# A change to a kernel

A Trainium2 kernel in raw Bass. Each change is traced through the code before it is run; then its result is given, and at the end why.

## The inputs

From the reference program:

~~~python
D_MODEL = 1024
BATCH = 1
SEQ = 128
DEPTH = 2
DEC_BATCH = 1
DEC_SEQ = 256
PAST_LEN = 128
GRID_W = 64
HEAD_DIM = 64
A_HEADS = 6
A_WIDTH = A_HEADS * HEAD_DIM
LORA_W = 64
LORA_A = 64
LORA_G = 128
N_DIR = 2
DECAY_SCALE = 0.606531
B_Q_HEADS = 6
B_KV_HEADS = 2
B_WIDTH = B_Q_HEADS * HEAD_DIM
KV_WIDTH = B_KV_HEADS * HEAD_DIM
ROPE_THETA = 10000.0
Q_BLOCK = 128
POOL_WINDOWS = (2, 4, 8, 16)
C_GROUPS = 4
C_GROUP_W = 64
C_WIDTH = C_GROUPS * C_GROUP_W
MIX_WIDTH = A_WIDTH + B_WIDTH + C_WIDTH
IN_SPLITS = (A_WIDTH, A_WIDTH, A_WIDTH, N_DIR * LORA_W, N_DIR * LORA_A, LORA_G,
             B_WIDTH, KV_WIDTH, KV_WIDTH, C_WIDTH)
IN_COLS = sum(IN_SPLITS)
N_GROUPS = 4
EXP_PER_GROUP = 4
N_EXPERTS = N_GROUPS * EXP_PER_GROUP
TOP_K_INNER = 2
D_EXPERT = 256
ALPHA = (2 * DEPTH) ** 0.25
BETA = (8 * DEPTH) ** -0.25
LN_EPS = 1e-5
GN_EPS = 64e-5
QK_EPS = 1e-6
kernel_name = "hybrid_rwkv7_gqa_pool_hmoe_diffusion_step"
F32 = jnp.float32
~~~

The reference program's inputs, by name, type and shape:

~~~text
x_prompt: float32 [1, 128, 1024]
x_sample: float32 [1, 256, 1024]
state_rwkv: float32 [1, 2, 2, 6, 64, 64]
cache_k: float32 [1, 2, 128, 2, 64]
cache_v: float32 [1, 2, 128, 2, 64]
c: float32 [1, 1024]
c_ctx: float32 [1024]
w_in: float32 [2, 1024, 2432]
w_out: float32 [2, 1024, 1024]
w_mod: float32 [2, 1024, 6144]
b_mod: float32 [2, 6144]
ln1_g: float32 [2, 1024]
ln1_b: float32 [2, 1024]
ln2_g: float32 [2, 1024]
ln2_b: float32 [2, 1024]
rw_w0: float32 [2, 2, 384]
rw_w2: float32 [2, 2, 64, 384]
rw_a0: float32 [2, 2, 384]
rw_a2: float32 [2, 2, 64, 384]
rw_g2: float32 [2, 128, 384]
rw_kk: float32 [2, 384]
rw_ka: float32 [2, 384]
rw_rk: float32 [2, 6, 64]
rw_gn_g: float32 [2, 384]
rw_gn_b: float32 [2, 384]
q_norm: float32 [2, 64]
k_norm: float32 [2, 64]
pool_w: float32 [2, 4, 64, 64]
pool_scale: float32 [2, 256]
rt_grp_w: float32 [2, 1024, 4]
rt_grp_b: float32 [2, 4]
rt_exp_w: float32 [2, 1024, 16]
rt_exp_b: float32 [2, 16]
moe_w1: float32 [2, 16, 1024, 256]
moe_w3: float32 [2, 16, 1024, 256]
moe_w2: float32 [2, 16, 256, 1024]
~~~

## The kernel

This version passes the check below. Parts that the changes do not touch are left out, as marked.

~~~python
from contextlib import ExitStack
import numpy as np
import concourse.bass as bass
from concourse import mybir
ALU = mybir.AluOpType
ACT = mybir.ActivationFunctionType
AX = mybir.AxisListType
F32 = mybir.dt.float32
U8 = mybir.dt.uint8
BF16 = mybir.dt.bfloat16
P = 128
DEPTH = 2
# ... lines 13 to 15 left out
T = SEQ + DEC
NT = T // P
GRID_W = 64
HD = 64
AH = 6
NJ = AH // 2
KVH = 2
GRP = 3
# ... lines 24 to 31 left out
LEVELS = 6
C = 64
# ... lines 34 to 57 left out
ORDER = [("mod", 0, i) for i in range(MOD_FIRST)]
# ... lines 59 to 72 left out
    slot_of, prev_of, last, turn, over = [], [], [-1] * (RING + EXTRA), 0, 0
    for n, (kind, _, _) in enumerate(ORDER):
        if kind in ("mod", "in", "out"):
            slot, turn = min(range(RING), key=lambda i: last[i] + USED_LATE.get(ORDER[last[i]], 0) if last[i] >= 0 else i - RING), 0
        elif kind in ("over13", "over2"):
# ... lines 78 to 82 left out
        last[slot] = n
# ... lines 84 to 92 left out
    kind, _, i = item
# ... lines 94 to 108 left out
def constants():
    f = np.float32
    ident = np.eye(P, dtype=f)
# ... lines 112 to 129 left out
        tt = np.arange(length)
# ... lines 131 to 138 left out
    s, tt = np.arange(P)[:, None], np.arange(P)[None, :]
# ... lines 140 to 144 left out
        same = s2 // (2 * b) == t2 // (2 * b)
# ... lines 146 to 148 left out
    before = np.stack([s2 < t2, s2 > t2], 1).astype(f)
    upto = np.stack([s2 <= t2, s2 >= t2], 1).astype(f)
    half_masks = np.stack([upto, upto, before], 2)
    half_ident = np.tile(np.eye(C, dtype=f), (2, 1))
# ... lines 153 to 159 left out
def build(nc, a, out):
    y_prompt, y_sample, new_state, new_k, new_v = out
    with ExitStack() as ctx:
        def sb(name, shape, dt=F32):
            return ctx.enter_context(nc.sbuf_tensor(name, shape, dt))
        def sem(name):
            return ctx.enter_context(nc.semaphore(name))
        psum = ctx.enter_context(nc.psum_tensor("bank", [P, 8, 512], F32))
        bank = [psum[:, i, :] for i in range(8)]
        n_mats = a["mats"].shape[1]
        cst = sb("cst", [P, n_mats])
        at = [0]
# ... lines 172 to 174 left out
        ident, head_ones, rot = const(P), const(P), const(P)
# ... lines 176 to 179 left out
        half_masks = const(2 * 3 * C).rearrange("p (d m n) -> p d m n", d=2, m=3)
        half_ident = const(C)
        token = const(NT)
        lev = sb("lev", [P, LEVELS, 4, C], U8)
# ... lines 184 to 191 left out
        mixed = u
# ... lines 193 to 200 left out
        plan = sb("plan", [1, 1 + OVERS], mybir.dt.int32)
        row_in = sb("row_in", [P, PASSES], mybir.dt.int32)
        row_out = sb("row_out", [P, PASSES], mybir.dt.int32)
        u_rows = nc.dram_tensor("u_rows", [T, D], F32).ap()
# ... lines 205 to 212 stand in the diff
        route_b = sb("route_b", [1, 20])
        ctx_k = sb("ctx_k", [P, P])
        ctx_v = sb("ctx_v", [P, P])
        state_nat = sb("state_nat", [P, NJ, P])
# ... lines 217 to 219 left out
        def view(*shape):
            n = int(np.prod(shape))
            v = region[:, off[0]:off[0] + n]
            off[0] += n
            assert off[0] <= REGION, off[0]
            if len(shape) == 2:
                v = v.rearrange("p (a b) -> p a b", a=shape[0])
            if len(shape) == 3:
                v = v.rearrange("p (a b c) -> p a b c", a=shape[0], b=shape[1])
            return v
        r_t = view(NJ, T)
        kk_t = view(NJ, T)
        v_t = view(NJ, T)
        kd_t = view(2, NJ, T)
        b_t = view(2, NJ, T)
# ... lines 235 to 239 left out
        y_tok = y_t.rearrange("p j n -> p (j n)").rearrange("p (t n) -> p t n", t=NT)
# ... lines 241 to 246 left out
        xx_m = view(NJ, 4, C)
        at_m = view(NJ, 4, C)
        ut_m = view(NJ, 2 * 4, C)
        be_kd = view(2, NJ, 2 * P)
        r_al = view(2 * 2, NJ, 2 * P)
        tok_m = view(2, NJ, 2 * P)
# ... lines 253 to 259 stand in the diff
        s_sum = view(NJ, 2, C)
# ... lines 261 to 324 left out
        rows = view(DEPTH, P)
# ... lines 326 to 343 left out
        tok_mm, a_mm, t_mm, x_mm, msc_mm, lv_mm = (sem("tok_mm"), sem("a_mm"), sem("t_mm"), sem("x_mm"),
                                                   sem("msc_mm"), sem("lv_mm"))
        ry_mm, sa_mm, st_mm, yo_mm = sem("ry_mm"), sem("sa_mm"), sem("st_mm"), sem("yo_mm")
# ... lines 347 to 352 left out
        over_mm, un_mm = sem("over_mm"), sem("un_mm")
# ... lines 354 to 360 stand in the diff
        g1_in, n1_in, g2_in, n2_in = sem("g1_in"), sem("n1_in"), sem("g2_in"), sem("n2_in")
# ... lines 362 to 372 left out
        scaled_up, at_up, x_up, si_up = sem("scaled_up"), sem("at_up"), sem("x_up"), sem("si_up")
        msc_up, rs_up, s_up, y_up = sem("msc_up"), sem("rs_up"), sem("s_up"), sem("y_up")
# ... lines 375 to 381 left out
        x_init = sem("x_init")
        def tiles(s):
            return ((0, 0), (1, 2), (2, 1))[s]
        def tc(t):
            return slice(t * P, (t + 1) * P)
# ... lines 387 to 407 left out
        def rows64(p):
            return slice(p * C, (p + 1) * C)
        def parity(hh, d):
            return hh if d == 0 else 1 - hh
        def chunk(n, d):
            s, hh = divmod(n, 2)
            return 2 * tiles(s)[d] + parity(hh, d)
        def step(l, n, j):
            return NJ * (6 * l + n) + j + 1
        def inner_step(l, n, j):
            return NJ * (5 * l + n - 1) + j + 1
        def lev_step(l, s, k, j):
# ... lines 420 to 425 stand in the diff
            kind, l, i = ORDER[n]
            if kind == "mod":
                return mod_mm, N_MOD * l + i + 1
            if kind == "in":
# ... lines 430 to 447 left out
        def row(eng, at_row, n, src, cols=P, to=0, done=None):
# ... lines 449 to 452 left out
        def _(sp):
            def item(n, first_expert=None):
                kind, l, i = ORDER[n]
# ... lines 456 to 467 left out
                def halves(dst, src):
# ... lines 469 to 474 left out
                elif kind == "in" and i == 2:
# ... lines 476 to 478 left out
                    for hq in range(GRP * KVH):
                        to = P * (hq % GRP) + HD * (hq // GRP)
# ... lines 481 to 544 left out
        def _(pool):
# ... lines 546 to 578 left out
            for l in range(DEPTH):
# ... lines 580 to 588 left out
                if l == 0:
                    pool.wait_ge(score_mm, 1)
                    pool.dma_start(y_rows.rearrange("(a p) n -> a p n", p=P),
# ... lines 592 to 602 stand in the diff
                                       g_sb.rearrange("p (k n) -> p k n", k=4)).then_inc(g_out, 16)
                pool.wait_ge(so_cp, l + 1)
# ... lines 605 to 608 left out
                pool.wait_ge(exp_up, 6 * (3 * l + 3))
                pool.wait_ge(g_out, 16 * (l + 1))
                pool.dma_start(rows_a, g_rows[0:2].unsqueeze(0).broadcast_to([P, 2, D])).then_inc(g1_in, 16)
                pool.wait_ge(proj_mm, NT * HALVES * l + 1)
                for k, name in enumerate(("ln1_g", "ln1_b")):
                    pool.dma_start(rows_b[:, k, :], a[name][l:l + 1].broadcast_to([P, D])).then_inc(n1_in, 16)
# ... lines 615 to 657 left out
        def _(pe):
# ... lines 659 to 662 left out
            def attention(l):
                def scores(u):
# ... lines 665 to 672 left out
                    for to, keys, at in spans:
                        for g in range(KVH):
                            rows = slice(g * HD, (g + 1) * HD)
# ... lines 676 to 725 left out
            def pooling_out(l):
                for c in range(2):
                    pe.wait_ge(pool_cp, 2 * l + c + 1)
                    for g in range(2):
                        rows_g = slice(g * HD, (g + 1) * HD)
                        last = pe.matmul(pool_bank(c)[rows_g, 0:T], pool_w[rows_g, c, :], pool_d[rows_g, c, :],
                                         start=True, stop=True)
                    last.then_inc(poolw_mm, 1)
# ... lines 734 to 755 stand in the diff
                        last = pe.transpose(bank[6][:, tc(j)], state_nat[:, j, :], ident)
                    last.then_inc(si_mm, 1)
# ... lines 758 to 773 stand in the diff
                        pe.wait_ge(scaled_up, 2 * n + 2)
                        pe.wait_ge(tok_cp, 4 * (n + 1))
                    else:
                        pe.wait_ge(msc_up, NJ * n + j)
                    for d in range(2):
                        for e in range(2):
                            for p in range(2):
                                pe.matmul(bank[6 + e][rows64(p), 3 * d * C:(3 * d + 1) * C],
                                          of(2, j, d, p)[rows64(e)], of(0, j, d, p)[rows64(e)], start=True, stop=True)
                        for e in range(2):
                            for p in range(2):
                                last = pe.matmul(bank[6 + e][rows64(p), (3 * d + 1) * C:(3 * d + 3) * C].rearrange("p (m n) -> p m n", m=2),
# ... lines 786 to 810 stand in the diff
                    pe.wait_ge(t_cp, lev_step(l, s, k, j))
# ... lines 812 to 818 left out
                for k in range(1, LEVELS):
                    first_product(k, 0)
                    if k > 1:
                        second_product(k - 1, NJ - 1)
# ... lines 823 to 828 stand in the diff
                    if 2 <= k < 2 + NJ:
                        masked(k - 2)
                second_product(LEVELS - 1, NJ - 1)
# ... lines 832 to 851 stand in the diff
                        if sub == 2:
                            pe.wait_ge(si_up, l + 1)
# ... lines 854 to 861 stand in the diff
                                    last = pe.matmul(bank[2 * j + e][rows64(parity(hh, d)), m * C:(m + 1) * C],
                                                     of(1 - m, j, d, parity(hh, d))[rows64(e)], s_t[rows64(e), j, d, :],
                                                     start=True, stop=True)
                        last.then_inc(ry_mm, 1)
# ... lines 866 to 872 stand in the diff
                            pe.wait_ge(x_up, lev_step(l, s, LEVELS - 1, j))
# ... lines 874 to 882 stand in the diff
                        if sub < 5:
                            for m in range(2):
                                for d in range(2):
                                    for e in range(2):
                                        rows = rows64(parity(hh, d))
                                        of_e = slice(j * P + e * C, j * P + (e + 1) * C)
                                        rhs = v_tok[rows, tiles(s)[d], of_e] if m == 0 else sa_s[rows, j, e * C:(e + 1) * C]
# ... lines 890 to 907 stand in the diff
# ... lines 908 to 921 left out
            def mod_turn(l, i, lo=0, dst=bank[7]):
# ... lines 923 to 926 left out
                pe.transpose(dst[:, lo:lo + P], mod_row[:, :], ident).then_inc(modt_mm, 1)
# ... lines 928 to 951 left out
            for l in range(DEPTH):
# ... lines 953 to 1105 left out
                    rwkv_step(l, s)
# ... lines 1107 to 1112 stand in the diff
                    w = item_in("out", l, half).rearrange("p (c n) -> p c n", c=KT)
                    for c in cs:
                        last = pe.matmul(proj_bank(t, half)[:, :], mixed[:, c, tc(t)], w[:, c, :], start=(c == NJ),
# ... lines 1116 to 1118 left out
                pe.wait_ge(y_up, step(l, 5, NJ - 1))
# ... lines 1120 to 1128 left out
                def project_tile(t, half):
                    project(t, half, ([] if t == 0 else others) + list(range(NJ))).then_inc(proj_mm, 1)
# ... lines 1131 to 1138 left out
                def token_rows(t):
                    for half in range(HALVES):
                        for q in range(4):
                            last = pe.transpose(bank[2 * t + half][:, tc(q)], u[:, 4 * half + q, tc(t)], ident)
                        last.then_inc(utok_mm, 1)
                for half in range(HALVES):
                    project_tile(0, half)
                for half in range(HALVES):
# ... lines 1147 to 1158 stand in the diff
                keep_running(bank[6], 3)
# ... lines 1160 to 1184 left out
                def hidden(p):
                    n = ROUNDS * l + p
                    of = {}
# ... lines 1188 to 1205 left out
                def down(p):
                    n = ROUNDS * l + p
                    of = {}
# ... lines 1209 to 1299 left out
        def _(act):
            def copy(dst, src):
                return act.activation(dst, src, ACT.Copy)
# ... lines 1303 to 1416 left out
            def attention(l):
                def width(u):
                    return P if u < GRP else T
                def exps(u):
                    act.wait_ge(max_up, NP * l + u + 1)
                    if u >= 2:
                        act.wait_ge(pt_mm, NP * l + u - 1)
                    for g in range(KVH):
                        act.activation(prob[u % 2][:, g, 0:width(u)], bank[score_bank(u) + g][:, 0:width(u)], ACT.Exp,
                                       bias=stat[:, 0, 2 * u + g:2 * u + g + 1], scale=HD ** -0.5,
                                       accum_out=stat[:, 1, 2 * u + g:2 * u + g + 1]).then_inc(prob_up, 1)
                def turned(u):
# ... lines 1429 to 1431 left out
                    for g in range(KVH):
                        copy(prob_t[u % 2][:, g, 0:width(u)], bank[6 + g][:, 0:width(u)]).then_inc(pt_cp, 1)
# ... lines 1434 to 1444 left out
                for c in range(2):
                    act.wait_ge(pool_mm, 2 * l + c + 1)
# ... lines 1447 to 1453 stand in the diff
                    with_t, sign = (((1, -1), (0, -1), (1, 1)), ((0, 1), (1, 1), (0, -1)))[d][kind]
                    act.activation(dst[:, :, tc(d)].rearrange("p j (c n) -> p j c n", c=2), runs[:, :, :, with_t:with_t + C], ACT.Exp,
                                   scale=sign * DECAY).then_inc(exp_up, 1)
# ... lines 1457 to 1460 left out
            def group_square(l, t):
                act.wait_ge(gn_c, NT * l + t + 1)
                act.activation(gn_q[:, t, :], y_tok[:, t, :], ACT.Square).then_inc(gn_sq, 1)
            def rwkv_step(l, s):
# ... lines 1465 to 1468 left out
                if s == 1:
# ... lines 1470 to 1472 left out
                    copy(state_out[:, :, :].rearrange("p j n -> p (j n)"), bank[7][:, 0:T]).then_inc(so_cp, 1)
                def tok(g):
                    w = 4 if g % 2 == 0 else 2
# ... lines 1476 to 1483 stand in the diff
                        if l + 1 < DEPTH and j == 1 and k >= 2:
                            mod_turned(l + 1, 4 * s + k - 2, 2 * P, bank[3])
# ... lines 1486 to 1506 stand in the diff
                for hh in range(2):
                    for j in range(NJ):
                        act.wait_ge(sa_mm, step(l, 2 * s + hh, j))
                        copy(sa_s[:, j, :], bank[2 * j][:, 4 * C:6 * C]).then_inc(sa_cp, 1)
# ... lines 1511 to 1522 left out
            for l in range(DEPTH):
                front(l)
                attention(l)
                for c in range(2):
                    act.wait_ge(poolw_mm, 2 * l + c + 1)
                    act.activation(mixed[:, 2 * NJ + c, :], pool_bank(c)[:, 0:T], ACT.Copy,
                                   scale=par[:, l, PSC + c:PSC + c + 1]).then_inc(poolw_cp, 1)
                act.wait_ge(gt_mm, l + 1)
                copy(g_sb, bank[4][0:KT, :]).then_inc(gt_cp, 1)
                act.wait_ge(rates_up, 2 * NJ * (l + 1))
                act.activation(edge, centre, ACT.Exp, scale=-DECAY).then_inc(edge_up, 1)
# ... lines 1534 to 1622 left out
        def _(dve):
            steps = [0]
            def mark(ins):
                steps[0] += 1
                ins.then_inc(vec_step, 1)
                return steps[0]
            def after(n=None):
                dve.wait_ge(vec_step, steps[0] if n is None else n)
            def link(ins):
                mark(ins)
                after()
# ... lines 1634 to 1746 left out
            def decays(l, d, j):
# ... lines 1748 to 1756 left out
                tt(run[:, lo:lo + NC, :], run[:, lo:lo + NC, :],
                   centre[:, lo:lo + NC].unsqueeze(2).broadcast_to([P, NC, C + 1]), ALU.subtract).then_inc(rates_up, 1)
# ... lines 1759 to 1767 left out
            def attention(l):
                def maxima(u):
                    w = P if u < GRP else T
                    at = slice(2 * u, 2 * u + 2)
# ... lines 1772 to 1774 left out
                    ts(stat[:, 0, at], stat[:, 2, at], HD ** -0.5, None, ALU.mult).then_inc(max_up, 1)
                def normal(u):
                    w = P if u < GRP else T
                    at = slice(2 * u, 2 * u + 2)
# ... lines 1779 to 1784 left out
                for u in range(NP + 1):
                    if u < NP:
# ... lines 1787 to 1807 stand in the diff
                c0, c1 = chunk(n, 0), chunk(n, 1) - 1
                return pairs[:, 5 * j + c0:15 + 5 * j + c1 + 1:15 + c1 - c0]
            def wide_pair(v):
                return v.unsqueeze(2).broadcast_to([P, 2, C])
            def group_norm_mean(l, t):
                y = y_tok[:, t, :].rearrange("p (h n) -> p h n", h=AH)
                link(dve.tensor_reduce(gn_mu[:, t, :], y, AX.X, ALU.add))
                stt(y, gn_mu[:, t, :].unsqueeze(2).broadcast_to([P, AH, HD]), -1.0 / HD, y, ALU.mult, ALU.add).then_inc(gn_c, 1)
# ... lines 1816 to 1819 left out
            def group_norm_scale(l, t):
# ... lines 1821 to 1823 left out
                tt(y, y, gn_var[:, t, :].unsqueeze(2).broadcast_to([P, AH, HD]), ALU.mult).then_inc(gn_up, 1)
# ... lines 1825 to 1840 stand in the diff
                    link(tt(pairs.rearrange("p (i c) -> p i c", c=NC - 1), edges[:, :, 0:NC - 1], edges[:, :, 1:NC], ALU.mult))
                if s == 1:
# ... lines 1843 to 1846 left out
                    last.then_inc(si_up, 1)
                for k in range(1, LEVELS):
                    if 3 <= k < 3 + NJ:
                        unmask(l, s, k - 3)
                    if s == 1 and k == 2:
                        dve.wait_ge(y_up, step(l, 1, NJ - 1))
# ... lines 1853 to 1916 stand in the diff
                for t in range(1, NT):
# ... lines 1918 to 1927 left out
                for j in range(NJ):
                    after(first_step + j + 1)
                    dve.wait_ge(g_mm, NJ * l + j + 1)
                    tt(mixed[:, j, :], y_f[:, j, :], bank[3 + j][:, 0:T], ALU.mult).then_inc(mixa_up, 1)
# ... lines 1932 to 2185 left out
~~~

## The check

Each version is built for the chip and then run in the instruction-level simulator with its race detector on. The run must end, and the outputs must be finite and agree with the reference within bounds. A version can fail by a data race, a semaphore race, a deadlock, NaN or inf, wrong values, a read of memory that it has not written, or a refusal by the build. The simulator fills memory that was never written with NaN and refuses most reads of bytes that still belong to an earlier tile. The race detector takes semaphore waits and drains, with what follows from them, as order. Queue order serves between TensorE's matmuls and transposes, except in the row-tile case below; on another engine it does not order a compute instruction's write after an earlier compute instruction's read, whatever the distance. It also counts as data races, when nothing orders them, two engines on one PSUM bank and 32-partition quadrant, reads included; two matmuls from different row tiles of one tiling mode into one bank and quadrant; and two Pool instructions in which different Q7 cores both read or both write the same 16 partitions, the cores being counted from each operand's start partition. A wait on an engine's compute instruction covers its earlier compute instructions. Most reads of SBUF or PSUM bytes last written under another tensor's name are refused, padding included.

## Change 1, to the kernel above

~~~diff
--- before.py
+++ after.py
@@ -205,8 +205,9 @@
         y_rows = nc.dram_tensor("y_rows", [2 * T, D], F32).ap()
         g_rows = nc.dram_tensor("g_rows", [4, D], F32).ap()
         one_less_ka = sb("one_less_ka", [P, NJ])
-        lora_w2 = sb("lora_w2", [P, NJ * P])
-        lora_a2 = sb("lora_a2", [P, NJ * P])
+        lora_wa = sb("lora_wa", [P, 2 * NJ * P])
+        lora_w2, lora_a2 = lora_wa[:, 0:NJ * P], lora_wa[:, NJ * P:2 * NJ * P]
+        xx_b = lora_wa[:, :].rearrange("p (j q n) -> p j q n", j=NJ, q=4)
         lora_g2 = sb("lora_g2", [P, NJ * P])
         pool_w = sb("pool_w", [P, 2, HD])
         route_w = sb("route_w", [P, KT, 20])
@@ -253,7 +254,8 @@
         masked_m = view(NJ, 2 * 2 * 3, C)
         lv_m = view(NJ, 2 * 2 * 2, C)
         g_sb = region[0:KT, off[0] - NJ * 8 * C:off[0] - NJ * 8 * C + 4 * P]
-        rs_m = view(NJ, 2 * 2, C)
+        be_b = view(NJ, 2 * P)
+        kd_b = mixed[:, 0:2, :].rearrange("p a b -> p (a b)").rearrange("p (j n) -> p j n", j=NJ)
         sa_s = view(NJ, P)
         s_t = view(NJ, 2, C)
         s_end = view(NJ, 2, C)
@@ -354,7 +356,7 @@
         head_cp, cond_up, front_cp = sem("head_cp"), sem("cond_up"), sem("front_cp")
         kh_cp, ckt_cp, prob_up, pt_cp, o_cp = sem("kh_cp"), sem("ckt_cp"), sem("prob_up"), sem("pt_cp"), sem("o_cp")
         pool_cp, poolw_cp = sem("pool_cp"), sem("poolw_cp")
-        edge_up, exp_up, tok_cp, t_cp = sem("edge_up"), sem("exp_up"), sem("tok_cp"), sem("t_cp")
+        edge_up, exp_up, tok_cp, t_cp, at_cp = sem("edge_up"), sem("exp_up"), sem("tok_cp"), sem("t_cp"), sem("at_cp")
         lv_cp, sa_cp, so_cp = sem("lv_cp"), sem("sa_cp"), sem("so_cp")
         gn_rt, gn_sq, ln_rt = sem("gn_rt"), sem("gn_sq"), sem("ln_rt")
         gt_cp, g_out = sem("gt_cp"), sem("g_out")
@@ -420,6 +422,22 @@
             return NJ * ((LEVELS - 1) * (3 * l + s) + k - 1) + j + 1
         def kinds_of(s):
             return r_al[:, 2 * (s % 2):2 * (s % 2) + 2]
+        def inverse_of(s):
+            return (xx_m, xx_b)[s % 2]
+        def be_of(s):
+            return (be_kd[:, 0], be_b)[s % 2]
+        def kd_of(s):
+            return (be_kd[:, 1], kd_b)[s % 2]
+        def fresh_pairs(j, which):
+            return psum[:, 2 * j:2 * j + 2, 2 * which * C:2 * (which + 1) * C].rearrange("p e (d n) -> p d e n", d=2)
+        def value_bank(j):
+            return bank[6 + j % 2]
+        def yo_place(j, d):
+            return (bank[6], bank[7], bank[4 + d])[j][:, 6 * C:8 * C]
+        def yo_step(l, n, j):
+            return (2 * 6 + 1) * l + 2 * n + j + 1
+        def y_order(l, n, j):
+            return NJ * (6 * l + n) + (2, 3, 1)[j]
         def quads(ap):
             return ap.rearrange("p (m e) n -> p m e n", e=2)
         def used(n):
@@ -592,11 +610,11 @@
                                    a["zeros"].unsqueeze(0).broadcast_to([2 * NT, P, D])).then_inc(y_zero, 16)
                 for s in range(3):
                     for j in range(NJ):
-                        if s == 0:
+                        if s < 2:
                             pool.wait_ge(bonus_in, NJ * (l + 1))
                         else:
-                            pool.wait_ge(sa_mm, step(l, 2 * s - 1, j))
-                        pool.tensor_copy(xx_m[:, j], half_ident.unsqueeze(1).broadcast_to([P, 4, C])).then_inc(x_init, 1)
+                            pool.wait_ge(sa_mm, step(l, 1, j))
+                        pool.tensor_copy(inverse_of(s)[:, j], half_ident.unsqueeze(1).broadcast_to([P, 4, C])).then_inc(x_init, 1)
                     if s == 0:
                         pool.wait_ge(gt_cp, l + 1)
                         pool.dma_start(g_rows.rearrange("k (c p) -> c k p", p=P),
@@ -734,22 +752,25 @@
             def rwkv_step(l, s):
                 n = l * 3 + s
                 ra = kinds_of(s)
-                def of(kind, j, d, p):
-                    return (ra[:, 0], ra[:, 1], be_kd[:, 0], be_kd[:, 1])[kind][:, j, d * P + p * C:d * P + (p + 1) * C]
-                if s == 0:
-                    pe.wait_ge(poolw_cp, 2 * (l + 1))
-                pe.wait_ge(scaled_up, 2 * n + 1)
-                for j in range(NJ):
-                    if s > 0:
-                        pe.wait_ge(s_up, NJ * 5 * l + NJ * (2 * s - 1) + j + 1)
+                def of(kind, j, d, p, of_step=s):
+                    ra = kinds_of(of_step)
+                    return (ra[:, 0], ra[:, 1], be_of(of_step), kd_of(of_step))[kind][:, j, d * P + p * C:d * P + (p + 1) * C]
+                def removals(of_step, j):
+                    pe.wait_ge(scaled_up, 2 * (l * 3 + of_step) + 1)
+                    if of_step > 0:
+                        pe.wait_ge(x_up, lev_step(l, s, LEVELS - 1, j))
                     for which, (lhs, rhs) in enumerate(((1, 2), (2, 1))):
                         for d in range(2):
                             for e in range(2):
                                 for p in range(2):
                                     last = pe.matmul(bank[2 * j + e][rows64(p), (2 * which + d) * C:(2 * which + d + 1) * C],
-                                                     of(lhs, j, d, p)[rows64(e)], of(rhs, j, d, p)[rows64(e)],
+                                                     of(lhs, j, d, p, of_step)[rows64(e)], of(rhs, j, d, p, of_step)[rows64(e)],
                                                      start=True, stop=True)
                     last.then_inc(a_mm, 1)
+                if s == 0:
+                    pe.wait_ge(poolw_cp, 2 * (l + 1))
+                    for j in range(NJ):
+                        removals(0, j)
                 if s == 1:
                     pe.wait_ge(y_up, step(l, 1, NJ - 1))
                     for j in range(NJ):
@@ -758,16 +779,16 @@
                     for j in range(NJ):
                         last = pe.transpose(bank[7][:, tc(j)], s_end[:, j].rearrange("p d n -> p (d n)"), ident)
                     last.then_inc(so_mm, 1)
-                    pe.wait_ge(si_up, l + 1)
-                    pe.wait_ge(so_cp, l + 1)
                 elif s == 2:
                     pe.wait_ge(y_up, step(l, 3, NJ - 1))
                 def tok(g):
                     if g >= 2:
                         pe.wait_ge(tok_cp, 4 * n + g - 1)
+                    elif s == 1:
+                        pe.wait_ge(si_up if g == 0 else so_cp, l + 1)
                     for q in range(4 if g % 2 == 0 else 2):
                         jd = 4 * (g % 2) + q
-                        last = pe.transpose(bank[6 + g % 2][:, tc(q)], be_kd[:, g // 2, jd // 2, tc(jd % 2)], ident)
+                        last = pe.transpose(bank[6 + g % 2][:, tc(q)], (be_of, kd_of)[g // 2](s)[:, jd // 2, tc(jd % 2)], ident)
                     last.then_inc(tok_mm, 1)
                 def masked(j):
                     if j == 0:
@@ -786,25 +807,26 @@
                                                  of(3, j, d, p)[rows64(e)],
                                                  ra[rows64(e), :, j, d * P + p * C:d * P + (p + 1) * C], start=True, stop=True)
                     last.then_inc(msc_mm, 1)
-                tok(0)
-                tok(1)
+                xx = inverse_of(s)
                 def first_product(k, j):
                     if k == 1:
-                        pe.wait_ge(at_up, NJ * (n + 1))
+                        pe.wait_ge(at_up, NJ * n + j + 1)
+                        if s > 0:
+                            pe.wait_ge(s_up, NJ * 5 * l + NJ * (2 * s - 1) + j + 1)
                     else:
                         pe.wait_ge(x_up, lev_step(l, s, k - 1, j))
                     for d in range(2):
                         for e in range(2):
                             for p in range(2):
                                 pe.matmul(bank[2 * j + p][rows64(e), d * C:(d + 1) * C],
-                                          at_m[rows64(p), j, 2 * d + e, :], xx_m[rows64(p), j, 2 * d + e, :],
+                                          at_m[rows64(p), j, 2 * d + e, :], xx[rows64(p), j, 2 * d + e, :],
                                           start=True, stop=True)
                     if l + 1 < DEPTH and j == 1 and k >= 2:
                         mod_turn(l + 1, 4 * s + k - 2, 2 * P, bank[3])
                     if l + 1 < DEPTH and j == 2 and k <= 4:
                         mod_rows(l + 1, 4 * s + k - 1, bank[5][:, tc(2)])
                     for d in range(2):
-                        last = pe.transpose(bank[2 * j + d][:, tc(1)], xx_m[:, j, 2 * d:2 * d + 2, :].rearrange("p e n -> p (e n)"),
+                        last = pe.transpose(bank[2 * j + d][:, tc(1)], xx[:, j, 2 * d:2 * d + 2, :].rearrange("p e n -> p (e n)"),
                                             ident)
                     last.then_inc(t_mm, 1)
                 def second_product(k, j):
@@ -823,6 +845,9 @@
                     for j in range(1, NJ):
                         first_product(k, j)
                         second_product(k, j - 1)
+                        if k == 1 and j == 1:
+                            tok(0)
+                            tok(1)
                     if k == 1:
                         tok(2)
                         tok(3)
@@ -832,20 +857,23 @@
                 if l + 1 < DEPTH:
                     pe.wait_ge(modt_cp, N_MOD * (l + 1) + 4 * (s + 1))
                 def values(j):
-                    pe.wait_ge(msc_up, NJ * n + j + 1)
-                    pe.wait_ge(x_up, lev_step(l, s, LEVELS - 1, min(j + 1, NJ - 1)))
+                    pe.wait_ge(msc_up, NJ * (n + 1))
+                    if j == 2:
+                        pe.wait_ge(lv_cp, NJ * n + 1)
                     for hh in range(2):
                         for e in range(2):
                             for m, which in enumerate((2, 1)):
                                 for d in range(2):
                                     rows = rows64(parity(hh, d))
                                     at = ((2 * hh + e) * 2 + m) * C
-                                    last = pe.matmul(bank[3 + j][rows, at:at + C], masked_m[rows, j, 6 * e + 3 * d + which, :],
+                                    last = pe.matmul(value_bank(j)[rows, at:at + C], masked_m[rows, j, 6 * e + 3 * d + which, :],
                                                      v_tok[rows, tiles(s)[d], j * P + e * C:j * P + (e + 1) * C],
                                                      start=True, stop=True)
                     last.then_inc(lv_mm, 1)
                 for j in range(NJ):
                     values(j)
+                    if s < 2:
+                        removals(s + 1, j)
                 for hh in range(2):
                     sub = 2 * s + hh
                     def read(j):
@@ -854,8 +882,11 @@
                         else:
                             pe.wait_ge(s_up, NJ * 5 * l + NJ * (sub - 1) + j + 1)
                         if hh == 0:
-                            pe.wait_ge(x_up, lev_step(l, s, LEVELS - 1, min(2 * j + 1, NJ - 1)))
-                            pe.wait_ge(lv_cp, NJ * n + min(2 * j, NJ))
+                            pe.wait_ge(x_up, lev_step(l, s, LEVELS - 1, j))
+                            if s < 2:
+                                pe.wait_ge(at_up, NJ * (n + 1) + j + 1)
+                        if j == 2 and sub != 2:
+                            pe.wait_ge(y_up, y_order(l, sub - 1, 2))
                         for m in range(2):
                             for e in range(2):
                                 for d in range(2):
@@ -866,7 +897,7 @@
                     def solve(j):
                         if sub == 0:
                             pe.wait_ge(lv_cp, NJ * n + NJ)
-                            pe.wait_ge(x_up, lev_step(l, s, LEVELS - 1, NJ - 1))
+                            pe.wait_ge(at_up, NJ * (n + 1) + j + 1)
                         else:
                             pe.wait_ge(rs_up, inner_step(l, sub, j))
                         if hh == 0:
@@ -874,9 +905,8 @@
                         for e in range(2):
                             for d in range(2):
                                 rows = rows64(parity(hh, d))
-                                rhs = lv_m[rows, j, 4 * hh + 2 * e, :] if sub == 0 else rs_m[rows, j, 2 * e, :]
-                                last = pe.matmul(bank[2 * j][rows, (4 + e) * C:(5 + e) * C],
-                                                 xx_m[rows, j, 2 * d + e, :], rhs, start=True, stop=True)
+                                last = pe.matmul(bank[2 * j][rows, (4 + e) * C:(5 + e) * C], xx[rows, j, 2 * d + e, :],
+                                                 lv_m[rows, j, 4 * hh + 2 * e, :], start=True, stop=True)
                         last.then_inc(sa_mm, 1)
                     def outputs(j):
                         pe.wait_ge(sa_cp, step(l, sub, j))
@@ -890,18 +920,23 @@
                                         last = pe.matmul(bank[2 * j + d][rows64(e), 2 * C:3 * C],
                                                          tok_m[rows, 1 - m, j, d * P + e * C:d * P + (e + 1) * C], rhs,
                                                          start=(m == 0), stop=(m == 1))
-                            last.then_inc(st_mm, 1)
-                        if j == 2:
-                            pe.wait_ge(y_up, step(l, sub, 0))
-                        elif hh == 1:
-                            pe.wait_ge(y_up, step(l, sub - 1, j if j == 1 else 2))
+                            if j < 2:
+                                last.then_inc(st_mm, 1)
+                        if j < 2:
+                            if hh == 0:
+                                pe.wait_ge(lv_cp, NJ * (n + 1))
+                            else:
+                                pe.wait_ge(y_up, y_order(l, sub - 1, j))
                         for e in range(2):
                             for d in range(2):
                                 rows = rows64(parity(hh, d))
-                                last = pe.matmul(bank[6 + j % 2][rows, e * C:(e + 1) * C],
+                                last = pe.matmul(yo_place(j, d)[rows, e * C:(e + 1) * C],
                                                  masked_m[rows, j, 6 * e + 3 * d, :], sa_s[rows, j, e * C:(e + 1) * C],
                                                  start=True, stop=True)
-                        last.then_inc(yo_mm, 1)
+                        if j == 2 and sub < 5:
+                            last.then_inc(st_mm, 1)
+                        else:
+                            last.then_inc(yo_mm, 1)
                     if sub > 0:
                         for j in range(NJ):
                             read(j)
@@ -1107,6 +1142,8 @@
                 for j in range(NJ):
                     if j == 0:
                         pe.wait_ge(rs_up, inner_step(l, 5, NJ - 1))
+                    if j == 1:
+                        pe.wait_ge(y_up, y_order(l, 5, 2))
                     pe.matmul(bank[3 + j][:, 0:T], lora_g2[:, tc(j)], lo_g, start=True, stop=True).then_inc(g_mm, 1)
                 pe.wait_ge(poolw_cp, 2 * (l + 1))
                 def project(t, half, cs):
@@ -1147,12 +1184,12 @@
                     project_tile(1, half)
                 turn_tile(2 * l + 1, 0)
                 project_tile(2, 0)
-                project_tile(2, 1)
                 turn_tile(2 * l + 1, 1)
                 route_logits(0)
+                project_tile(2, 1)
                 route_logits(1)
+                token_rows(0)
                 turn_tile(2 * l + 1, 2)
-                token_rows(0)
                 token_rows(1)
                 route_logits(2)
                 token_rows(2)
@@ -1447,7 +1484,7 @@
                     copy(pool_d[:, c, :], pool_bank(c)[:, 0:T]).then_inc(pool_cp, 1)
                 heads(2)
             def exps(s, kind):
-                dst = be_kd[:, 0] if kind == 2 else kinds_of(s)[:, kind]
+                dst = be_of(s) if kind == 2 else kinds_of(s)[:, kind]
                 for d in range(2):
                     t = tiles(s)[d]
                     runs = run[:, 18 * d:18 * d + 18, :].rearrange("p (j c) n -> p j c n", j=NJ)[:, :, 2 * t:2 * t + 2, :]
@@ -1476,8 +1513,12 @@
                     act.wait_ge(tok_mm, 4 * n + g + 1)
                     copy(tok_m[:, g // 2].rearrange("p j n -> p (j n)")[:, 512 * (g % 2):512 * (g % 2) + w * P],
                          bank[6 + g % 2][:, 0:w * P]).then_inc(tok_cp, 1)
-                tok(0)
-                tok(1)
+                def removals_in(of_step, j):
+                    act.wait_ge(a_mm, NJ * (l * 3 + of_step) + j + 1)
+                    act.activation(quads(at_m[:, j]), fresh_pairs(j, 0), ACT.Copy).then_inc(at_cp, 1)
+                if s == 0:
+                    for j in range(NJ):
+                        removals_in(0, j)
                 for k in range(1, LEVELS):
                     for j in range(NJ):
                         act.wait_ge(t_mm, lev_step(l, s, k, j))
@@ -1486,21 +1527,23 @@
                         if l + 1 < DEPTH and j == 2 and k <= 4:
                             mod_rows(l + 1, 4 * s + k - 1, bank[5][:, tc(2)])
                         copy(ut_m[:, j].rearrange("p (b q) n -> p b (q n)", b=2), psum[:, 2 * j:2 * j + 2, 0:4 * C]).then_inc(t_cp, 1)
+                        if k == 1 and j == 1:
+                            tok(0)
+                            tok(1)
                     if k == 1:
                         tok(2)
                         tok(3)
-                    if s < 2 and k == LEVELS - 1:
-                        act.wait_ge(msc_mm, NJ * (n + 1))
-                        exps(s + 1, 2)
-                        exps(s + 1, 1)
-                        exps(s + 1, 0)
+                    if s < 2 and k <= 3:
+                        exps(s + 1, 3 - k)
                 for j in range(NJ):
                     act.wait_ge(lv_mm, NJ * n + j + 1)
                     if s == 0 and j == 0:
                         act.wait_ge(g_out, 16 * (l + 1))
-                    if s == 1 and j == 0:
-                        act.wait_ge(y_up, step(l, 0, NJ - 1))
-                    copy(lv_m[:, j].rearrange("p q n -> p (q n)"), bank[3 + j][:, :]).then_inc(lv_cp, 1)
+                    if s > 0 and j == 0:
+                        act.wait_ge(y_up, step(l, 2 * s - 1, NJ - 1))
+                    copy(lv_m[:, j].rearrange("p q n -> p (q n)"), value_bank(j)[:, :]).then_inc(lv_cp, 1)
+                    if s < 2:
+                        removals_in(s + 1, j)
                 if s == 1:
                     group_square(l, 0)
                     group_sqrt(l, 0)
@@ -1787,21 +1830,25 @@
                         maxima(u)
                     if u >= 1:
                         normal(u - 1)
-            def scaled(l, s):
+            def scaled(l, s, part):
                 n = l * 3 + s
                 ra = kinds_of(s)
-                dve.wait_ge(exp_up, 6 * n + 4)
-                for d in range(2):
-                    t = tiles(s)[d]
-                    mark(tt(be_kd[:, 1, :, tc(d)], be_kd[:, 0, :, tc(d)], kd_t[:, d, :, tc(t)], ALU.mult))
-                    tt(be_kd[:, 0, :, tc(d)], be_kd[:, 0, :, tc(d)], b_t[:, d, :, tc(t)], ALU.mult)
-                    last = stt(ra[:, 1, :, tc(d)], kk_t[:, :, tc(t)], -1.0, ra[:, 1, :, tc(d)], ALU.mult, ALU.mult)
-                last.then_inc(scaled_up, 1)
-                dve.wait_ge(exp_up, 6 * (n + 1))
-                for d in range(2):
-                    part = ra[:, 0, :, tc(d)]
-                    last = tt(part, part, r_t[:, :, tc(tiles(s)[d])], ALU.mult)
-                last.then_inc(scaled_up, 1)
+                if part < 2:
+                    dve.wait_ge(exp_up, 6 * n + 4)
+                    t = tiles(s)[part]
+                    mark(tt(kd_of(s)[:, :, tc(part)], be_of(s)[:, :, tc(part)], kd_t[:, part, :, tc(t)], ALU.mult))
+                    mark(tt(be_of(s)[:, :, tc(part)], be_of(s)[:, :, tc(part)], b_t[:, part, :, tc(t)], ALU.mult))
+                    last = stt(ra[:, 1, :, tc(part)], kk_t[:, :, tc(t)], -1.0, ra[:, 1, :, tc(part)], ALU.mult, ALU.mult)
+                    if part == 0:
+                        mark(last)
+                    else:
+                        last.then_inc(scaled_up, 1)
+                else:
+                    dve.wait_ge(exp_up, 6 * (n + 1))
+                    for d in range(2):
+                        of_r = ra[:, 0, :, tc(d)]
+                        last = tt(of_r, of_r, r_t[:, :, tc(tiles(s)[d])], ALU.mult)
+                    last.then_inc(scaled_up, 1)
             def end_of(n, j):
                 return edge[:, 18 * 0 + 6 * j + chunk(n, 0):18 + 6 * j + chunk(n, 1) + 1:18 + chunk(n, 1) - chunk(n, 0)]
             def next_of(n, j):
@@ -1825,16 +1872,17 @@
             def rwkv_step(l, s):
                 n = l * 3 + s
                 if s == 0:
-                    scaled(l, s)
-                for j in range(NJ):
-                    dve.wait_ge(x_init, NJ * n + j + 1)
-                    dve.wait_ge(a_mm, NJ * n + j + 1)
-                    for e in range(2):
-                        b = bank[2 * j + e]
-                        dve.copy_predicated(quads(xx_m[:, j])[:, :, e, :], lev[:, 0, 2:4, :],
-                                            b[:, 2 * C:4 * C].rearrange("p (d n) -> p d n", d=2))
-                        last = dve.tensor_copy(quads(at_m[:, j])[:, :, e, :], b[:, 0:2 * C].rearrange("p (d n) -> p d n", d=2))
-                    last.then_inc(at_up, 1)
+                    for part in range(3):
+                        scaled(l, s, part)
+                def removals_in(of_step, j):
+                    m = NJ * (l * 3 + of_step) + j + 1
+                    dve.wait_ge(x_init, m)
+                    dve.wait_ge(at_cp, m)
+                    dve.copy_predicated(quads(inverse_of(of_step)[:, j]), lev[:, 0, 2:4, :].unsqueeze(2).broadcast_to([P, 2, 2, C]),
+                                        fresh_pairs(j, 1)).then_inc(at_up, 1)
+                if s == 0:
+                    for j in range(NJ):
+                        removals_in(0, j)
                 if s == 0:
                     dve.wait_ge(edge_up, l + 1)
                     edges = edge.rearrange("p (i c) -> p i c", c=NC)
@@ -1853,64 +1901,95 @@
                         group_norm_mean(l, 0)
                     for j in range(NJ):
                         dve.wait_ge(x_mm, lev_step(l, s, k, j))
-                        dve.copy_predicated(quads(xx_m[:, j]), lev[:, k, 2:4, :].unsqueeze(2).broadcast_to([P, 2, 2, C]),
+                        dve.copy_predicated(quads(inverse_of(s)[:, j]), lev[:, k, 2:4, :].unsqueeze(2).broadcast_to([P, 2, 2, C]),
                                             psum[:, 2 * j:2 * j + 2, 0:2 * C].rearrange("p e (d n) -> p d e n", d=2)).then_inc(x_up, 1)
+                    if s < 2 and k >= 3:
+                        scaled(l, s + 1, k - 3)
                 if s < 2:
-                    scaled(l, s + 1)
+                    for j in range(NJ):
+                        removals_in(s + 1, j)
                 if s == 1:
                     group_norm_var(l, 0)
                     group_norm_scale(l, 0)
-                for hh in range(2):
+                def solved_for(hh):
                     sub = 2 * s + hh
+                    for j in range(NJ):
+                        dve.wait_ge(ry_mm, inner_step(l, sub, j))
+                        dve.wait_ge(lv_cp, NJ * n + j + 1)
+                        rest = lv_m[:, j, 4 * hh:4 * hh + 4, :].rearrange("p (e m) n -> p e (m n)", e=2)
+                        tt(rest, psum[:, 2 * j:2 * j + 2, 0:2 * C], rest, ALU.add).then_inc(rs_up, 1)
+                def states(hh):
+                    sub = 2 * s + hh
+                    for j in range(NJ):
+                        dve.wait_ge(st_mm, NJ * 5 * l + NJ * sub + j + 1)
+                        fresh = psum[:, 2 * j:2 * j + 2, 2 * C:3 * C]
+                        to = s_end if sub == 1 else s_t
+                        times = end_of(sub, j) if sub == 1 else next_of(sub, j)
+                        if sub == 0:
+                            tt(to[:, j], fresh, wide_pair(times), ALU.mult).then_inc(s_up, 1)
+                        else:
+                            link(tt(s_sum[:, j], fresh, s_t[:, j], ALU.add))
+                            tt(to[:, j], s_sum[:, j], wide_pair(times), ALU.mult).then_inc(s_up, 1)
+                def result(hh, j):
+                    sub = 2 * s + hh
+                    rest = lv_m[:, j, 4 * hh:4 * hh + 4, :].rearrange("p (e m) n -> p e m n", e=2)[:, :, 1, :]
                     if sub > 0:
-                        for j in range(NJ):
-                            dve.wait_ge(ry_mm, inner_step(l, sub, j))
-                            dve.wait_ge(lv_cp, NJ * n + j + 1)
-                            dve.wait_ge(y_up, step(l, sub - 1, j))
-                            after()
-                            tt(rs_m[:, j].rearrange("p (e m) n -> p e (m n)", e=2), psum[:, 2 * j:2 * j + 2, 0:2 * C],
-                               lv_m[:, j, 4 * hh:4 * hh + 4, :].rearrange("p (e m) n -> p e (m n)", e=2),
-                               ALU.add).then_inc(rs_up, 1)
-                    if sub < 5:
-                        for j in range(NJ):
-                            dve.wait_ge(st_mm, NJ * 5 * l + NJ * sub + j + 1)
-                            fresh = psum[:, 2 * j:2 * j + 2, 2 * C:3 * C]
-                            to = s_end if sub == 1 else s_t
-                            times = end_of(sub, j) if sub == 1 else next_of(sub, j)
-                            if sub == 0:
-                                tt(to[:, j], fresh, wide_pair(times), ALU.mult).then_inc(s_up, 1)
-                            else:
-                                link(tt(s_sum[:, j], fresh, s_t[:, j], ALU.add))
-                                tt(to[:, j], s_sum[:, j], wide_pair(times), ALU.mult).then_inc(s_up, 1)
-                    for j in range(NJ):
-                        dve.wait_ge(yo_mm, step(l, sub, j))
-                        fresh = bank[6 + j % 2][:, 0:2 * C].rearrange("p (e n) -> p e n", e=2)
-                        rest = lv_m[:, j, 4 * hh:4 * hh + 4, :] if sub == 0 else rs_m[:, j]
-                        rest = rest.rearrange("p (e m) n -> p e m n", e=2)[:, :, 1, :]
-                        if sub > 0:
-                            dve.wait_ge(rs_up, inner_step(l, sub, j))
-                        def part(d):
-                            rows = slice(0, P) if s == 0 else rows64(parity(hh, d))
-                            return rows, y_tok[rows, tiles(s)[d], tc(j)].rearrange("p (e n) -> p e n", e=2)
-                        if sub in (0, 2, 3):
-                            for d in range(1 if s == 0 else 2):
-                                rows, dst = part(d)
-                                last = tt(dst, fresh[rows], rest[rows], ALU.add)
-                            last.then_inc(y_up, 1)
-                        else:
-                            tt(rest, fresh, rest, ALU.add).then_inc(y_up, 1)
-                            dve.wait_ge(y_up, step(l, sub, j))
-                            for d in range(1 if s == 0 else 2):
-                                rows, dst = part(d)
-                                mark(tt(dst, dst, rest[rows], ALU.add))
+                        dve.wait_ge(rs_up, inner_step(l, sub, j))
+                    if j == 2 and sub < 5:
+                        dve.wait_ge(st_mm, NJ * 5 * l + NJ * (sub + 1))
+                    halves = range(1 if s == 0 and j < 2 else 2)
+                    def part(d):
+                        rows = rows64(parity(hh, d)) if len(halves) == 2 else slice(0, P)
+                        return (rows, y_tok[rows, tiles(s)[d], tc(j)].rearrange("p (e n) -> p e n", e=2),
+                                yo_place(j, d)[rows].rearrange("p (e n) -> p e n", e=2))
+                    if sub in (0, 2, 3):
+                        if j < 2:
+                            dve.wait_ge(yo_mm, yo_step(l, sub, j))
+                        for d in halves:
+                            rows, dst, fresh = part(d)
+                            last = tt(dst, fresh, rest[rows], ALU.add)
+                        last.then_inc(y_up, 1)
+                    elif s == 0:
+                        dve.wait_ge(y_up, step(l, 0, NJ - 1))
+                        for d in halves:
+                            rows, dst, fresh = part(d)
+                            mark(tt(dst, dst, rest[rows], ALU.add))
+                        after()
+                        if j < 2:
+                            dve.wait_ge(yo_mm, yo_step(l, sub, j))
+                        for d in halves:
+                            rows, dst, fresh = part(d)
+                            last = tt(dst, dst, fresh, ALU.add)
+                        last.then_inc(y_up, 1)
+                    else:
+                        if j < 2 or sub == 5:
+                            dve.wait_ge(yo_mm, yo_step(l, sub, j))
+                        for d in halves:
+                            rows, dst, fresh = part(d)
+                            last = tt(rest[rows], fresh, rest[rows], ALU.add)
+                        last.then_inc(y_up, 1)
+                        dve.wait_ge(y_up, y_order(l, sub, j))
+                        for d in halves:
+                            rows, dst, fresh = part(d)
+                            mark(tt(dst, dst, rest[rows], ALU.add))
+                if s > 0:
+                    solved_for(0)
+                states(0)
+                result(0, 2)
+                solved_for(1)
+                result(0, 0)
+                result(0, 1)
+                if s < 2:
+                    states(1)
+                result(1, 2)
+                result(1, 0)
+                result(1, 1)
                 after()
             def unmask(l, s, j):
                 n = l * 3 + s
                 dve.wait_ge(msc_mm, NJ * n + j + 1)
-                for e in range(2):
-                    last = tt(masked_m[:, j, 6 * e:6 * e + 6, :].rearrange("p m n -> p (m n)"), bank[6 + e][:, 0:6 * C],
-                              half_masks.rearrange("p d m n -> p (d m n)"), ALU.mult)
-                last.then_inc(msc_up, 1)
+                tt(masked_m[:, j].rearrange("p (e m) n -> p e (m n)", e=2), psum[:, 6:8, 0:6 * C],
+                   half_masks.rearrange("p d m n -> p (d m n)").unsqueeze(1).broadcast_to([P, 2, 6 * C]), ALU.mult).then_inc(msc_up, 1)
             def heads_norm(l):
                 for j in range(NJ):
                     mark(ts(v_t[:, j, :], v_t[:, j, :], par[:, l, GNB + j:GNB + j + 1], None, ALU.add))
~~~

### Trace

1. The diff, hunk by hunk.
- `lora_wa` replaces two tensors; `xx_b` overlays all 768 columns.
- `rs_m` becomes `be_b` (both 768 columns); `kd_b` overlays `mixed[:, 0:2]`.
- New semaphore `at_cp`; helpers alternate buffers by `s % 2`; `yo_place`, `yo_step`, `y_order`.
- Pool: identity into `inverse_of(s)`, new waits.
- PE: `removals` moves one step early; `tok(0..1)` moves into level 1; `values` goes to banks 6, 7, 6; `read`, `solve`, `outputs` get new waits and increments; `g` waits `y_up`; projection order changes.
- ACT: `removals_in` copies `at_m`; `exps(s+1)` moves to levels 1 to 3; `lv_m` copy waits change.
- DVE: `scaled` is split; `removals_in`; `lv_m` is updated in place; results run in the order 2, 0, 1; `unmask` becomes one instruction.

2. Counts. `yo_mm`: subs 0 to 4 give two increments, sub 5 gives three, 13 a layer, as `(2 * 6 + 1) * l`; `yo_step(0, 5, 2)` = 13. `st_mm`: j = 0, 1 after the state matmuls, j = 2 after the output matmuls, three per sub below 5, 15 a layer. `y_up` rises in the order j = 2, 0, 1 within each sub, matching `(2, 3, 1)[j]`. `exps` kinds run 2, 1, 0, so `6 * n + 4` covers kinds 2 and 1. All agree.

3. Is there a cycle? For s = 0, PE runs `values(0)`, `removals(1,0)`, `values(1)`, `removals(1,1)`, then `values(2)` waits `lv_cp` ≥ 1, given by ACT's first copy. `removals(1, j)` needs `scaled_up` ≥ 3 from `scaled(l, 1, 1)` at DVE level 4, which needs `exp_up` ≥ 10 from ACT level 2. Pool gives `x_init` 4 to 6 after the `g_rows` DMA, and 7 to 9 after `sa_mm` of sub 1. In sub 0, `result(0,2)` needs `st_mm` 3, with `outputs(0)` waiting only `lv_cp` ≥ 3. `solved_for(1)` needs `read(2)`, which needs `y_up` 1, already given. `outputs(0)` of sub 1 waits `y_up` 2 from `result(0,0)`, needing `yo_mm` 1. No cycle forms.

4. Banks 0 to 5 under early removals. PE writes banks 2j, 2j+1 after `x_up` of level 5 for j, the last DVE read there. ACT's `ut_m` copy is covered by `t_cp` in `second_product`; `mod_turned` by `modt_cp`. ACT reads `fresh_pairs(j, 0)`, then DVE reads `fresh_pairs(j, 1)` behind `dve.wait_ge(at_cp, m)`. `solve(j)` in sub 0 and `read(j)` in sub 2 wait `at_up` ≥ `NJ * (n + 1) + j + 1` before writing. `at_m[:, j]` is rewritten after `a_mm`, which follows step s's `first_product` on PE. Closed.

5. Banks 6 and 7. `values` waits all three `msc_up`; `values(2)` reuses bank 6 after `lv_cp` ≥ `NJ * n + 1`. `outputs(j<2)` waits `lv_cp` ≥ `NJ * (n + 1)` for hh = 0, and `y_order(l, sub - 1, j)` for hh = 1. At s = 1, `tok(0)` waits `si_up`, `tok(1)` waits `so_cp`; `step(l, 1, 2)` = 6 is still the last `y_up` of sub 1. Ordered.

6. Row tiles. For j < 2 the two d values use different row tiles and write partitions `rows`, so different quadrants. For j = 2 the state matmuls of direction d read rows `parity(hh, d)` and write bank 4+d on all partitions; the output matmul writes `bank[4 + d]` from that same row tile. `solve(2)` wrote bank 4 earlier and is covered by `sa_cp`. `read(2)` waits `y_order(l, sub - 1, 2)`; for sub 2, `y_up` ≥ 6 was waited at the step's start. No conflict.

7. DVE same-engine orders. The Trainium skill, "VectorE: DVE Perf Modes", warns that consecutive DVE ops need a semaphore for read-after-write. `s_sum[:, j]` rewrite: `st_mm` follows PE's `read(j)`, which waited `s_up` (`si_up` at sub 2). `result` waits `rs_up` before reading `rest`. Sub 1 waits `y_up` ≥ 3 before rereading `y_tok`, then `after()`. Sub 5 rereads sub 3 and sub 4 writes behind the step-end `after()` and the wait on `y_order`, which covers earlier DVE instructions. In `scaled`, line 2 rewrites `be_of(s)` after line 1 reads it; it also reads it in place, the pair is unchanged from the old block, and it is the one order not closed by a printed wait.

8. Do early `exps` overwrite live data? `exps(1, 2)` writes `be_b`, first used here in layer 0. At s = 1, `exps(2, 2)` writes `be_kd[:, 0]`, last read by PE in step 0, covered by `t_mm`. At level 2, `exps(2, 1)` writes `r_al[:, 1]`, read by `read(j)` of sub 1, earlier on PE than `t_mm` of step 1. Level 3 behaves likewise. DVE's `scaled` accesses precede `scaled_up`, which PE waited. Closed.

9. `lv_m` rewrite. The first copy of step s waits `y_up` ≥ `step(l, 2s - 1, 2)`. For s = 1 that is 6, carried by the last read of `result(1,1)` in the `elif s == 0` branch or after it. For s = 2 it is 12; sub 3 takes the `(0, 2, 3)` branch, whose last instruction carries it. The trailing marks of subs 4 and 5 precede only the next layer. PE reads in `solve` are covered by `lv_mm`.

10. `kd_b`. `mixed[:, 0:2]` is 2 × 384 = 768 columns, NJ × 256. `mixed = u`, the same tensor name. DVE writes it at levels 3 and 4 of step 0, long after the input projections on PE; `project` reads chunks 0 to 2 only after `mixa_up` rewrites them, behind `g_mm`, which follows PE's step 1 reads. Besides `token_rows`, any other reader of `u[:, 0:2]` lies in lines left out.

11. `xx_b`. Pool writes it over `lora_w2` and `lora_a2` after `bonus_in` ≥ `NJ * (l + 1)`. Whether that covers the LoRA matmuls, and what the layer 1 reload waits on, lies in lines left out. Its last reader is `solve` of sub 3, mid-layer. For s = 2, `xx_m` is rewritten after `sa_mm` of sub 1, its last reader.

12. Legality. The new ACT copy and `copy_predicated` use three free dimensions and one PSUM input. `unmask` spans banks 6 and 7 with one PSUM input. In the `elif s == 0` branch both SBUF inputs use the same `rows`. Space is unchanged.

13. After sub 5, `g` matmuls write banks 3, 4, 5: j = 0 waits `rs_up`, j = 1 waits `y_order(l, 5, 2)` = 16, the last read of banks 4 and 5. The projection reorder keeps the order among `proj_mm`, `utok_mm` and each other kind; `token_rows(0)` on banks 0, 1 now precedes `turn_tile(2)`, whose banks and waits are left out.

14. Weighing. The printed lines show matching counts, no cycle and no unordered bank use. The riskiest new access is Pool's write of `xx_b` over the LoRA weights, guarded by `pool.wait_ge(bonus_in, NJ * (l + 1))`; next come the reordered projection tail and `kd_b`. A race would be the likeliest failure, but the forecast is a pass.

Verdict before the run: it passes the check (chance of passing: 62 in 100).

### Result

The version passed the check. It also gave the right result on a Trainium2 chip.

## Why change 1 passed

A near version failed with a data race:

~~~text
PsumBankConflict: PSUM bank conflict (core 0): PE WRITE(bank) and the earlier PE WRITE(bank) both use PSUM bank 4, partitions 64-95, and nothing orders them: the earlier instruction is PE instruction #1447 and engine PE is only synchronized with PE instructions through #1417. PSUM collision: two Tensor Engine matmuls from different row tiles (stationary operands at SBUF partitions 0 and 64, tiling mode 64x64) write the same PSUM bank quadrant (partitions 64-127 and 64-127) without ordering. The PE array runs different row tiles of one tiling mode concurrently; on trn2 this is NRT error 1004 (PSUM_COLLISION) at 4 or more fp32 columns per matmul and silently wrong sums at 1-2 columns.
[cut]
~~~

From that version to this one (the hunks that bear on the fault; one other is left out):

~~~diff
--- before.py
+++ after.py
@@ -433,6 +433,6 @@
         def value_bank(j):
             return bank[6 + j % 2]
-        def yo_place(j):
-            return (bank[6], bank[7], bank[4])[j][:, 6 * C:8 * C]
+        def yo_place(j, d):
+            return (bank[6], bank[7], bank[4 + d])[j][:, 6 * C:8 * C]
         def yo_step(l, n, j):
             return (2 * 6 + 1) * l + 2 * n + j + 1
@@ -931,5 +931,5 @@
                             for d in range(2):
                                 rows = rows64(parity(hh, d))
-                                last = pe.matmul(yo_place(j)[rows, e * C:(e + 1) * C],
+                                last = pe.matmul(yo_place(j, d)[rows, e * C:(e + 1) * C],
                                                  masked_m[rows, j, 6 * e + 3 * d, :], sa_s[rows, j, e * C:(e + 1) * C],
                                                  start=True, stop=True)
@@ -1933,5 +1933,4 @@
                 def result(hh, j):
                     sub = 2 * s + hh
-                    fresh = yo_place(j).rearrange("p (e n) -> p e n", e=2)
                     rest = lv_m[:, j, 4 * hh:4 * hh + 4, :].rearrange("p (e m) n -> p e m n", e=2)[:, :, 1, :]
                     if sub > 0:
~~~

The weakest place is the `j == 2` output matmul, which the change moves into banks that the state matmuls of `outputs(2)` have just written with no wait between. The deciding rule is in the message and in the Trainium skill, "PSUM — Partial Sum Buffer": two TensorE writes from different row tiles of one tiling mode into one bank and quadrant collide, and queue order does not separate them.

The state matmuls of direction d take `tok_m[rows, ...]` with `rows = rows64(parity(hh, d))` and write `bank[2 * j + d][rows64(e), 2 * C:3 * C]` for both e. Bank 4 thus gets all 128 partitions from the row tile of d = 0, bank 5 from that of d = 1.

The near version sent both directions to `bank[4]`. At hh = 0 the d = 1 output matmul has its stationary operand at partition 64 and writes partitions 64-127, which the e = 1, d = 0 state matmul has just written from partition 0. That fits the message: bank 4, operands at 0 and 64, partitions 64-127.

`bank[4 + d]` keeps each bank on one row tile, so queue order suffices. The second hunk passes `d` through and the third drops the single `fresh` view; in the passing version `part(d)` makes DVE read each half from its own bank through `yo_place(j, d)[rows]`. The earlier kernel wrote these outputs to `bank[6 + j % 2]`, where no state matmul writes.

The trace in hindsight. Step 6 decided it: it matched the row tile of the state matmuls with that of `bank[4 + d]`, the line the near version lacked.

Step 3 is false in "`outputs(0)` waiting only `lv_cp` ≥ 3": it first waits `pe.wait_ge(sa_cp, step(l, sub, j))`, value 1 in sub 0 of layer 0. That adds no cycle. Step 7 is false in "Sub 5 rereads sub 3 and sub 4 writes": by `tiles(s)` and `parity(hh, d)`, sub 4 rereads the `y_tok` halves that sub 3 wrote and sub 5 those that sub 2 wrote; the wait on `y_order` covers both.

Steps 10, 11 and 13 rested on left-out lines. The pass settles them for the checker: no race was reported on `kd_b`, on `xx_b` behind `bonus_in`, or in the reordered projection tail. The same holds for the `be_of(s)` pair left open in step 7. Step 14 ranked `xx_b` riskiest; the near run points to `yo_place`.

To carry over. When a matmul output moves into a PSUM bank that other matmuls write with no semaphore wait between, compare the start partitions of their stationary operands for each quadrant written. Writers from different row tiles of one tiling mode need separate banks, separate quadrants, a wait or an explicit drain.
